# A change to a kernel

A Trainium2 kernel in raw Bass. Each change is traced through the code before it is run; then its result is given, and at the end why.

## The inputs

From the reference program:

~~~python
D_MODEL = 1024
BATCH = 1
SEQ = 256
DEPTH = 1
MIX_WIDTH = D_MODEL
HEAD_DIM = 64
A_WIDTH = D_MODEL // 4
B_WIDTH = D_MODEL // 2
C_WIDTH = D_MODEL // 4
A_HEADS = A_WIDTH // HEAD_DIM
B_HEADS = B_WIDTH // HEAD_DIM
C_GROUPS = C_WIDTH // HEAD_DIM
IN_COLS = 2 * A_WIDTH + 3 * B_WIDTH + 2 * C_WIDTH
CHUNK = 128
MOBA_BLOCK = 256
MOBA_TOPK = 3
Q_BLK = 64
CONV_WIDTH = 31
MEM_LEN = 256
X_HEADS = 4
X_HEAD_DIM = D_MODEL // X_HEADS
D_FF = 4 * D_MODEL
EPS = 1e-6
DEPTH_2 = 2
N_MIXERS = 3
GRID_W = 64
Q_BLOCK = 128
D_FF_2 = 2816
FFN_RES = 0.5
DIFF_HEAD_DIM = 64
DIFF_HEADS = D_MODEL // (2 * DIFF_HEAD_DIM)
ROPE_THETA = 500000.0
ROPE_DIMS = DIFF_HEAD_DIM // 4
NA_HEAD_DIM = 64
NA_HEADS = D_MODEL // NA_HEAD_DIM
NA_WIN_H = 8
NA_WIN_W = 16
GQA_HEAD_DIM = 64
GQA_Q_HEADS = D_MODEL // GQA_HEAD_DIM
GQA_KV_HEADS = GQA_Q_HEADS // 4
AXIAL_THETA = 10000.0
N_A = len(range(0, DEPTH_2, N_MIXERS))
N_B = len(range(1, DEPTH_2, N_MIXERS))
_drawn_inputs = setup_inputs
def setup_inputs(seed=0):
    out = dict(first_inputs(seed))
    for name, value in second_inputs(seed + 1).items():
        if name != "x":
            out[name + "_2"] = value
    return out
def setup_inputs(seed=0):
    import zlib
    import numpy as np
    out = dict(_drawn_inputs(seed))
    spreads = {}
    factors = {'gate_ln_g': 10.465,
     'gate_ln_b': 21.841,
     'b_s': 16.519,
     'conv_gn_b': 12.221,
     'na_rpb_2': 5.675,
     'b_dw': 3.172,
     'conv_gn_g': 2.922,
     'diff_lambda_2': 2.835}
    for name, (base, spread) in spreads.items():
        noise = np.random.default_rng([zlib.crc32(name.encode()), seed]).standard_normal(out[name].shape)
        drawn = base * np.exp(spread * noise) if base else spread * noise
        out[name] = __import__('jax').numpy.asarray(drawn.astype(out[name].dtype))
    for name, factor in factors.items():
        out[name] = (out[name] * factor).astype(out[name].dtype)
    return out
~~~

## The kernel

This version passes the check below. Parts that the changes do not touch are left out, as marked.

~~~python
from collections import namedtuple
from contextlib import ExitStack
import numpy as np
import concourse.bass as bass
from concourse import mybir
F32 = mybir.dt.float32
F32R = mybir.dt.float32r
ACT = mybir.ActivationFunctionType
ALU = mybir.AluOpType
AX_X = mybir.AxisListType.X
P = 128
D = 1024
S = 256
KT = D // P
TT = S // P
EPS = 1e-6
NRAW = 7
NHI = 4
CH = 2048
FF1, FF2 = 4096, 2816
FAR = 1e30
FAR_MORE = 1e8
def attention(kind, units, fill):
    order = {"cross": "S0 .1 P2 W3 M0 Q2 .2 E0 N1 O3 .3 .4", "diff": "O5 S0 W3 P2 .1 M0 A3 Q2 .2 E0 N1 B3 .3 .4 Z4"}[kind]
    words = []
    for s in range(units + {"cross": 3, "diff": 5}[kind]):
        parts = [part.strip() for part in fill.get(s, "|||").split("|")]
        for token in order.split():
            if token[0] == ".":
                words.append(parts[int(token[1:]) - 1])
            elif 0 <= s - int(token[1:]) < units:
                words.append(f"{token[0]}{s - int(token[1:])}")
    return " ".join(words) + " "
def attention_pairs(pairs, fill):
    words = []
    for s in range(pairs + 2):
        parts = [part.strip() for part in fill.get(s, "|||").split("|")]
        now, last, out = s < pairs, 0 <= s - 1 < pairs, s >= 2
        words += [f"W{s - 2}"] * out + [f"P{2 * s - 2}"] * last + [f"S{s}"] * now + [parts[0]] + [f"P{2 * s - 1}"] * last
        words += [f"O{s - 2}"] * out + [f"Q{2 * s - 2} Q{2 * s - 1}"] * last + [parts[1]]
        words += [f"{name}{2 * s} {name}{2 * s + 1}" for name in "MEN"] * now + parts[2:]
    return " ".join(words) + " "
HEAD_GLU = ("ga0.0 add1 s gb0.0 gain1 s ua0.0 turn1 sq1 ub0.0 G0.0 H0.0 ga0.1 s gb0.1 G0.1 s ua0.1 s "
            "ub0.1 H0.1 s ")
BLOCK_GLU = ("ga{b} s T{a} gb{b} G{b}.0 G{b}.1 s ua{b} s ub{b} H{b}.0 H{b}.1 s da{a} s db{a} s ")
LAST_GLU = ("ma5.0 T4 ma5.1 s mb5.0 G5.0 H5.0 mb5.1 G5.1 H5.1 s da4.0 T5 db4.0 d5.0 ")
GLU = HEAD_GLU + "".join(BLOCK_GLU.format(a=b - 1, b=b) for b in range(1, 5)) + LAST_GLU
HEAD_RELU = ("ua0.0 add1 s ub0.0 gain1 s ua1.0 turn1 sq1 ub1.0 G0.0 H0.0 ua0.1 s ub0.1 G0.1 H0.1 s ua1.1 T0 s "
             "ub1.1 G1.0 H1.0 G1.1 H1.1 s da0 s db0 s ")
BLOCK_RELU = "ua{b} s T{a} ub{b} G{b}.0 H{b}.0 G{b}.1 H{b}.1 s da{a} s db{a} s "
RELU = (HEAD_RELU + "".join(BLOCK_RELU.format(a=b - 1, b=b) for b in range(2, 7)) +
        "ua7 s T6 ub7 G7.0 H7.0 G7.1 H7.1 s da6.0 T7 db6.0 da7.0 db7.0 ")
HEAD_QK = ("qa0.0 add1 s qb0.0 gain1 s sq1 rq0.0 ka0.0 turn1 kb0.0 tq0.0 rk0.0 qa0.1 s qb0.1 tk0.0 rq0.1 s ka0.1 "
           "tq0.1 kb0.1 rk0.1 s s va0.0 tk0.1 va0.1 h ")
PLAN = {
    "moba": ("g0 s a0 glu u0 mem s consts s lambda taps0 w0 s s gate_norm taps1 K0 s taps2 K1 s gate_scale taps3 K2 s "
             "taps4 K3 s mix taps5 Va0 s mix_raw taps6 Vb0 s taps7 Va1 s Vb1 s conv_mean mix_out conv_sq q0 s conv_var "
             "k0 s conv_root va0 s vb0 " +
             attention_pairs(4, {0: "||h|q1", 1: "||l|k1", 2: "||h l|o0.0", 3: "||h l conv_out|o0.1", 4: "o1.0||h l|o1.1",
                                 5: "||h l|o3.0"}) +
             "o2.0 post0 gain0 o3.1 o2.1a sq0 turna0 o2.1b post2 turnb0"),
    "cross": ("qa0.0 add1 s qb0.0 gain1 s sq1 rq0.0 qc0.0 turn1 qd0.0 tq0.0 rq1.0 qa0.1 s qb0.1 tq1.0 rq0.1 s qc0.1 "
              "tq0.1 h qd0.1 rq1.1 exp " +
              attention("cross", 4, {0: "tq1.1|||", 4: "||l h|o0.0", 5: "||l|o0.1", 6: "||h l|o1.0"}) +
              "o2.0 o3.0 post0 gain0 o1.1 h l o2.1 o3.1a sq0 turna0 o3.1b post2 turnb0"),
    "relu": RELU + "post0 gain0 da6.1 s db6.1 s da7.1 db7.1a sq0 turna0 db7.1b post2 turnb0",
    "glu0": GLU + "post0 gain0 da4.1 s db4.1 d5.1a sq0 turna0 d5.1b post2 turnb0",
    "diff": (HEAD_QK +
             attention("diff", 8, {0: "||l|vb0 rv0", 1: "||h l|qc0 qd0.0 rq1.0", 2: "|||qd0.1 rq1.1 h l kc0.0 tq1 kc0.1",
                                   3: "|||kd0.0 rk1.0 kd0.1 h tk1.0 rk1.1 l vc0.0 tk1.1 h vc0.1", 4: "||h l|vd0.0",
                                   5: "||l|vd0.1 rv1", 6: "||h|o0.0", 7: "|||o0.1", 8: "l h|||o1.0", 9: "l||h|o1.1a",
                                   10: "|||o1.1b", 11: "l|||o2.0a"}) +
             "h l o2.0b o3.0 post0 gain0 o2.1 o3.1a sq0 turna0 o3.1b post2 turnb0"),
    "glu1": GLU + "post0 gain0 da4.1 s db4.1 d5.1a sq0 turna0 d5.1b post2 turnb0",
    "glu2": GLU + "post0 gain0 da4.1 s db4.1 d5.1a sq0 turna0 d5.1b post2 turnb0",
    "near": (HEAD_QK +
             attention_pairs(8, {0: "||l|vb0 rv0", 1: "||h|qc0 qd0.0 rq1.0", 2: "||h l|qd0.1 rq1.1 kc0.0 tq1 kc0.1",
                                 3: "||l|kd0.0 rk1.0 h kd0.1 rk1.1 tk1.0 l vc0.0 h tk1.1", 4: "||h l|vc0.1 vd0.0",
                                 5: "||h l|vd0.1 rv1 o0.0", 6: "||h l|o0.1", 7: "||h l|o1.0", 8: "o1.1||h l|o2.0a",
                                 9: "||l|o2.0b"}) +
             "o3.0 post0 gain0 o2.1 o3.1a sq0 turna0 o3.1b post2 turnb0"),
    "glu3": GLU + "post0 da4.1 db4.1 d5.1 end1",
}
STAGES = list(PLAN)
FFN = ("relu", "glu0", "glu1", "glu2", "glu3")
IN_ROWS = [letter + part for letter in "qkv" for part in "abcd"]
CHUNK_NAMES = {"moba": "g a u w K Va Vb q k va vb o".split(), "relu": "ua ub da db".split(),
               "cross": IN_ROWS + ["o"], "diff": IN_ROWS + ["o"], "near": IN_ROWS + ["o"]}
GLU_NAMES = "ga gb ua ub da db ma mb d".split()
N_NORMS = len(STAGES)
TURN_HALVES = {"turn": (0, 1), "turna": (0,), "turnb": (1,)}
VALUES = ("Va", "Vb", "va", "vb")
Word = namedtuple("Word", "name digit half part c n first done at")
def read_plans():
    plans, chunks, c_next = {}, [], 0
    for at, kind in enumerate(STAGES):
        names = CHUNK_NAMES.get(kind, GLU_NAMES)
        seen, n_next, words = {}, 0, []
        for text in PLAN[kind].split():
            part = "ab".index(text[-1]) if "." in text and text[-1] in "ab" else None
            text = text if part is None else text[:-1]
            text, half = (text[:-2], int(text[-1])) if "." in text else (text, None)
            name = text.rstrip("0123456789")
            digit = int(text[len(name):] or 0)
            c = n = None
            first = done = False
            if name in names:
                first, done = (name, digit) not in seen, half != 0 and part != 0
                if first:
                    seen[name, digit] = c_next, n_next
                    chunks.append((kind, name, digit))
                    c_next += 1
                    n_next += kind == "moba" and name != "o" and name not in VALUES
                c, n = seen[name, digit]
            words.append(Word(name, digit, half, part, c, n, first, done, at))
        plans[kind] = words
    return plans, chunks
WORDS, CHUNKS = read_plans()
N_CHUNKS = len(CHUNKS)
AT_CHUNK = {key: c for c, key in enumerate(CHUNKS)}
LAST = [max(c for c, key in enumerate(CHUNKS) if key[0] == kind) for kind in STAGES]
LANDED = [16 * sum(2 if CHUNKS[i][1] in ("ma", "mb") else 1 for i in range(c % NRAW, c + 1, NRAW)) for c in range(N_CHUNKS)]
FIRST = [min(c for c, key in enumerate(CHUNKS) if key[0] == kind) for kind in STAGES]
ATT = {
    "moba": dict(units=8, u0=0, e0=0, pairs=True, scale=0.125, parts=1),
    "cross": dict(units=4, u0=8, e0=4, pairs=False, scale=1.0 / 16, parts=1),
    "diff": dict(units=8, u0=12, e0=8, pairs=False, scale=0.125, parts=2),
    "near": dict(units=16, u0=20, e0=16, pairs=True, scale=0.125, parts=1),
}
B0 = {"relu": 0, "glu0": 8, "glu1": 14, "glu2": 20, "glu3": 26}
GROUPS = {kind: [(w.name[0], "abcd".index(w.name[1]) // 2) for w in WORDS[kind] if w.first and w.name[1:] in ("a", "c")]
          for kind in ("cross", "diff", "near")}
QK0 = {"cross": 0, "diff": 2, "near": 6}
VV0 = {"diff": 0, "near": 2}
def number_of(letter, digit):
    return [w.n for w in WORDS["moba"] if (w.name, w.digit) == (letter, digit)][0]
def group_at(kind, letter, nb):
    g = GROUPS[kind].index((letter, nb))
    same = [i for i, other in enumerate(GROUPS[kind][:g + 1]) if (other[0] == "v") == (letter == "v")]
    return g, (VV0 if letter == "v" else QK0)[kind] + len(same)
OUT_ORDER = {kind: [w.digit for w in WORDS[kind] if w.name == "o" and w.first] for kind in ATT}
N_SMALL = 14
LAM_INIT = 0.8 - 0.6 * float(np.exp(-0.3 * 0))
def shape_tables():
# ... lines 145 to 160 left out
    window = np.tile(np.where(inside, 0.0, FAR).astype(np.float32), (2, 1))
# ... lines 162 to 164 left out
TABLE_COLS = 2 * P + 4 * 16 + 64 + 4
def build(nc, w, table, out):
    with ExitStack() as ctx:
        def sb(name, shape, dt=F32):
            return ctx.enter_context(nc.sbuf_tensor(name, shape, dt))
        def sem(name):
            return ctx.enter_context(nc.semaphore(name))
# ... lines 172 to 199 left out
        rows = gain[:, 1, :].rearrange("p (t n) -> p t n", t=TT)
        gate, hraw, dump = att_bias, prob, probT
        expd = t1[:, :, :]
        ws_raw = att_bias[:, 0, :].rearrange("p (h t) -> p h t", h=4)
        tab = sb("tab", [P, TABLE_COLS])
        ident = tab[:, 0:P]
        group_mean = tab[:, P:2 * P]
        cos = tab[:, 2 * P:2 * P + 32].rearrange("p (t d) -> p t d", t=TT)
        sin = tab[:, 2 * P + 32:2 * P + 64].rearrange("p (t d) -> p t d", t=TT)
        window = tab[:, 2 * P + 64:2 * P + 128]
        by_slope = tab[:, 2 * P + 128:TABLE_COLS]
        q_scale = sb("q_scale", [P, 2])
        par_rows = kT[0:68, 1, 0:P]
        par = sb("par", [P, 68])
        lam_rows = kT[:, 0, :].rearrange("p (a b) -> p a b", a=4)
        sub_gain = sb("sub_gain", [P, P])
        lam = sb("lam", [P, 8])
        minus_half = sb("minus_half", [P, 2])
        ssq = sb("ssq", [P, 64, 2])
        rstd = sb("rstd", [P, 64])
        neg_top = sb("neg_top", [P, 2, 4])
        denom = sb("denom", [P, 2, 4])
        inv_denom = sb("inv_denom", [P, 2, 4])
        ln_s = sb("ln_s", [P, 8])
        rope_t = att_bias[:, 1, :]
        sub_dump = att_bias[:, 1, 256:256 + P]
        sub_out = att_bias[:, 0, :].rearrange("p (a s) -> p a s", a=2)
        gated_u = sub_out[:, :, :].rearrange("p a s -> p (a s)")
        sub_stat = sb("sub_stat", [P, 2, 4])
        sub_eps = sb("sub_eps", [P, 4, 2])
        eps_col = sb("eps_col", [P, 1])
        first_gain, ones = t1[0:1, 0, :], t1[0:1, 1, 0:P]
        mem_rows = big[:, CH:2 * CH].rearrange("p (t d) -> p t d", t=TT)
        ps = ctx.enter_context(nc.psum_tensor("ps", [P, 8, 512], F32))
        landed = [sem(f"chunk_landed_{s}") for s in range(NRAW)]
        hi_done, lo_done, used, half_used = sem("hi_done"), sem("lo_done"), sem("chunk_used"), sem("chunk_half_used")
        gains_in = [sem("gain_post_in"), sem("gain_pre_in")]
        x_in = [sem(f"x_in_{t}") for t in range(TT)]
        mem_in, tab_in, small_in = sem("mem_in"), sem("tab_in"), sem("small_in")
        first_gain_in, ident_in, ones_set, gain_rows, first_hi, first_lo = (
            sem(n) for n in ("first_gain_in", "ident_in", "ones_set", "gain_rows", "first_hi", "first_lo"))
        bias_in, out_done = sem("bias_in"), sem("out_done")
        masked, const_set = sem("ws_masked"), sem("const_set")
        par_T, par_ready = sem("par_transposed"), sem("par_ready")
        y_bank, sq_post, r_post, y_scaled, x_new = (sem(n) for n in ("y_bank", "sq_post", "r_post", "y_scaled", "x_new"))
        sq_pre, r_pre, normed, turned, h_hi, h_lo = (sem(n) for n in ("sq_pre", "r_pre", "normed", "turned", "h_hi", "h_lo"))
        b_evac, vm_evac = sem("b_evac"), sem("values_evac")
        rows_out, rope_done, rows_turned, qk_evac, v_evac = (
            [sem(f"{n}_{t}") for t in range(TT)] for n in ("rows_out", "rope_done", "rows_turned", "qk_evac", "v_evac"))
        q_scaled = sem("q_scaled")
        gate_done, hraw_done, hid_turned, hid_hi, hid_lo = (
            sem(n) for n in ("gate_done", "hraw_done", "hid_turned", "hid_hi_done", "hid_lo_done"))
        s_ready, m_ready, e_ready, p_ready, t_ready, pt_ready, o_ready, o_hi, o_lo = (
            sem(n) for n in ("scores_ready", "max_ready", "exp_ready", "prob_ready", "probT_turned", "probT_ready",
                             "out_ready", "out_hi", "out_lo"))
        sub_sq_done, sub_r, sub_on, sub_turned = (sem(n) for n in ("sub_sq", "sub_r", "sub_on", "sub_turned"))
        v_centered, v_sq, v_r, v_normed, mix_ready, ya_raw, glu_ready, conv_done = (
            sem(n) for n in ("v_centered", "v_sq", "v_r", "v_normed", "mix_ready", "ya_raw", "glu_ready", "conv_done"))
        cm_ready, c_centered, c_sq, c_var, c_root, c_norm, c_silu, yc_hi, yc_lo, ya_hi, ya_lo = (
            sem(n) for n in ("conv_mean", "conv_centered", "conv_sq", "conv_var", "conv_root", "conv_norm",
                             "conv_silu", "yc_hi", "yc_lo", "ya_hi", "ya_lo"))
        lam_dot, lam_exp, lam_ready, bias_masked = sem("lam_dot"), sem("lam_exp"), sem("lam_ready"), sem("bias_masked")
        dve_link, act_link, pool_link = sem("dve_link"), sem("act_link"), sem("pool_link")
        def linker(eng, link_sem):
            count = [0]
            def link(ins):
                count[0] += 1
                ins.then_inc(link_sem, 1)
                eng.wait_ge(link_sem, count[0])
            return link
        def row_bcast(ap, n):
            return bass.AP(ap.tensor, ap.offset, [[0, P], [1, n]])
        def hi_part(c):
            return w_hi[:, c % NHI, :]
        def lo_part(c):
            return w_lo[:, c % NRAW, :]
        def first_half(chunk, n):
            return chunk.rearrange("p (k n) -> p k n", k=KT)[:, :, P * n:P * n + P]
        def b_bank(n):
            return ps[:, n % 2, :]
        def values_bank(word, t):
            return ps[:, (6 if word.name[0] == "v" or word.digit else 4) + t, :]
        def group_bank(g, t):
            return ps[:, 2 * (g % 2) + t, :]
        def score_bank(kind, u, part):
            return ps[:, 4 + (part if kind == "diff" else u % 2), :]
        def keys_of(kind, t):
            return P if kind == "moba" and t == 0 else S
        def turned_at(kind, kt, t):
            return 256 * kt + t * P - (P if kind == "moba" and kt else 0)
        PT_BANK, OUT_BANK = 6, 7
        def out_bank(kind, u):
            other = (kind == "cross" and u % 2) or (kind == "diff" and u in (5, 7))
            return ps[:, 4 if other else OUT_BANK, :]
        def turn_bank(n, t, b):
            return ps[:, 5 + 2 * b if n >= 2 else 4 + 2 * t + b, :]
        def up_bank(kind, b, t):
            return ps[:, (4 + 2 * (b % 2) if kind == "relu" else 6) + t, :]
        def hid_tiles(kind, b):
            return range(4 * (b % 2), 4 * (b % 2) + (2 if kind != "relu" and b == 5 else 4))
        def norm_at(word):
            if word.name == "end":
                return 1, word.at, None
            j = word.at - (word.digit == 1)
            return min(word.digit, 1), j, j + 2 if j < N_NORMS - 1 else None
        half = {3: 0.5, 5: 0.5, 6: 0.5, 8: 0.5}
        post_gains = [w["post_mix_g"][0], w["post_x_g"][0], w["post_ffn_g"][0]] + [
            w["norm_g_2"][layer, j] for layer in range(2) for j in (1, 3, 5)]
        pre_gains = [w["pre_mix_g"][0], w["mem_g"][0], w["pre_x_g"][0], w["pre_ffn_g"][0]] + [
            w["norm_g_2"][layer, j] for layer in range(2) for j in (0, 2, 4)]
        def wcols(m, c0, n, k0=0, kn=KT):
            return m[k0 * P:(k0 + kn) * P, c0:c0 + n].rearrange("(k p) n -> p k n", p=P)
        def wrows(m, r0):
            return m[r0:r0 + 256, :].rearrange("(k p) n -> p k n", p=P)
        block = ctx.enter_context(nc.Block())
        @block.sync
        def _(sp):
            def load(c, src, dims=KT):
                slot = c % NRAW
                if c >= NRAW:
                    sp.wait_ge(used, c - NRAW + 1)
                dst = raw[:, slot, :].rearrange("p (k n) -> p k n", k=dims)
                if len(src) == 1:
                    sp.dma_start(dst, src[0]).then_inc(landed[slot], 16)
                else:
                    for i, part in enumerate(src):
                        sp.dma_start(dst[:, :, 256 * i:256 * i + 256], part).then_inc(landed[slot], 16)
            def load_pre_gain(n):
                if n >= 2:
                    sp.wait_ge(normed, 2 * TT * n)
                if n >= 3 and STAGES[n - 2] in GROUPS:
                    kind = STAGES[n - 2]
                    for t in range(TT):
                        sp.wait_ge(rows_turned[t], QK0[kind] + sum(letter != "v" for letter, _ in GROUPS[kind]))
                sp.dma_start(gain[:, 1, :], row_bcast(pre_gains[n], D)).then_inc(gains_in[1], 16)
            def load_post_gain(j):
                if j:
                    sp.wait_ge(y_scaled, 2 * TT * j)
                sp.dma_start(gain[:, 0, :], row_bcast(post_gains[j], D)).then_inc(gains_in[0], 16)
            def load_mem():
                load_pre_gain(1)
                sp.dma_start(mem_rows, w["mem"][0].rearrange("(t p) d -> p t d", p=P)).then_inc(mem_in, 16)
            def load_small():
                sp.dma_start(tab[:, P:TABLE_COLS], table[:, P:TABLE_COLS]).then_inc(tab_in, 16)
                small = [
                    (ws_raw, w["w_s"][0].rearrange("h t s -> t h s")),
                    (par_rows[0:62, :], w["w_dw"][0].rearrange("k (i p) -> (k i) p", p=P)),
                    (par_rows[62:64, :], w["b_dw"][0].rearrange("(i p) -> i p", p=P)),
                    (par_rows[64:66, :], w["conv_gn_g"][0].rearrange("(i p) -> i p", p=P)),
                    (par_rows[66:68, :], w["conv_gn_b"][0].rearrange("(i p) -> i p", p=P)),
                    (sub_gain[:, :], row_bcast(w["diff_subln_2"][0], P)),
                    (ln_g, row_bcast(w["gate_ln_g"][0], 256)),
                    (ln_b, row_bcast(w["gate_ln_b"][0], 256)),
                    (lam_rows[:, :, :].rearrange("p a b -> p (a b)"), row_bcast(w["diff_lambda_2"][0, 0], 256)),
                    (dist, table[:, TABLE_COLS:TABLE_COLS + 512])]
                bs = w["b_s"][0]
                for odd in range(2):
                    for c in range(TT):
                        small.append((b_mix[64 * odd:64 * odd + 64, :, c * P:(c + 1) * P],
                                      bass.AP(bs.tensor, bs.offset + odd * P, [[0, 64], [2 * P, 2], [1, P]])))
                assert len(small) == N_SMALL
                for dst, src in small:
                    sp.dma_start(dst, src).then_inc(small_in, 16)
# ... lines 363 to 418 left out
            def load_bias(p):
                rpb = w["na_rpb_2"]
                r, c = p // 64, p % 64
                pool.dma_start(bias[p:p + 1], bass.AP(rpb.tensor, (5 - r) * 31 + 15 - c, [[465, 16], [31, 6], [1, 64]])
                               ).then_inc(bias_in, 16)
            def inverse_root(dst, src, ready, count, done):
                pool.wait_ge(ready, count)
                link(pool.tensor_scalar(dst, src, EPS, None, ALU.add))
                pool.tensor_tensor(dst, dst, minus_half[:, 0:1], ALU.pow).then_inc(done, 1)
            def row_root(k, ready, count, done):
                pool.wait_ge(ready, count)
                link(pool.tensor_scalar(rstd[:, k:k + 1], ssq[:, k, 0:1], ssq[:, k, 1:2], EPS, ALU.add, ALU.add))
                pool.tensor_tensor(rstd[:, k:k + 1], rstd[:, k:k + 1], minus_half[:, 0:1], ALU.pow).then_inc(done, 1)
            def pre_root(n, t):
                k = TT * n + t
                row_root(k, sq_pre, 2 * (k + 1), r_pre)
                if n >= 2 and STAGES[n - 1] in GROUPS:
                    pool.wait_ge(r_pre, k + 1)
                    pool.tensor_scalar(q_scale[:, t:t + 1], rstd[:, k:k + 1], -ATT[STAGES[n - 1]]["scale"], None,
                                       ALU.mult).then_inc(q_scaled, 1)
# ... lines 439 to 479 left out
        def _(act):
# ... lines 481 to 483 left out
            def split():
                c = next_chunk[0]
                next_chunk[0] += 1
                if c >= N_CHUNKS:
                    return
                act.wait_ge(landed[c % NRAW], LANDED[c])
                if c >= NHI:
                    act.wait_ge(used, c - NHI + 1)
                act.copy(hi_part(c), raw[:, c % NRAW, :]).then_inc(hi_done, 1)
            def split_first(n):
                if n == 0:
                    act.wait_ge(landed[0], 16)
                ins = act.copy(first_half(hi_part(0), n), first_half(raw[:, 0, :], n))
                ins.then_inc(first_hi, 1)
                if n:
                    next_chunk[0] = 1
            def square(src, b, acc, done, count):
                if dumped[b] is not None:
                    act.wait_ge(*dumped[b])
                act.activation(dump[:, b, :], src, ACT.Square, scale=1.0 / 32, accum_out=acc).then_inc(done, 1)
                dumped[b] = (done, count)
            def squares(n, src, src_ready):
                for t in range(TT):
                    for b in range(2):
                        src_ready(t, b)
                        to = (2 * CH, 0)[n] + t * D + 512 * b
                        act.activation(big[:, to:to + 512], src[:, t, 512 * b:512 * b + 512], ACT.Square, scale=1.0 / 32,
                                       accum_out=ssq[:, TT * n + t, b:b + 1]).then_inc(sq_pre, 1)
            def turned_hi(n, t, dst, halves=(0, 1)):
                for b in halves:
                    act.wait_ge(turned, 4 * n + 2 * t + b + 1)
                    act.copy(dst[0][:, 4 * b:4 * b + 4, t * P:(t + 1) * P],
                             turn_bank(n, t, b).rearrange("p (k s) -> p k s", k=4)).then_inc(h_hi, 1)
# ... lines 517 to 533 left out
            def unit_word(kind, part, u):
# ... lines 535 to 557 left out
                if part == "A":
# ... lines 559 to 561 left out
                    for t in range(TT):
                        if u or t:
                            act.wait_ge(sub_sq_done, TT * u + t)
                        act.activation(sub_dump, out_bank(kind, u)[:, t * P:(t + 1) * P], ACT.Square,
# ... lines 566 to 578 left out
            def other_step(name):
# ... lines 580 to 584 left out
                if name == "conv_sq":
                    act.wait_ge(c_centered, 1)
                    act.activation(glu_a, sig, ACT.Square).then_inc(c_sq, 1)
                if name == "conv_root":
                    act.wait_ge(c_var, 1)
                    act.wait_ge(const_set, 2)
                    act.activation(glu_a, ps[:, 3, :], ACT.Sqrt, bias=eps_col[:, 0:1]).then_inc(c_root, 1)
                if name == "conv_out":
                    act.wait_ge(c_norm, 1)
                    for i in range(2):
# ... lines 595 to 609 left out
            def values_out(word):
                dst = vv if word.name[0] == "v" else vm
                for t in range(TT):
                    act.wait_ge((half_used, used)[t], word.c + 1)
                    act.copy(dst[:, t, 512 * word.digit:512 * word.digit + 512], values_bank(word, t)).then_inc(vm_evac, 1)
            def product_out(name, digit, n):
                bank = b_bank(n)
# ... lines 617 to 693 left out
            for kind in STAGES:
                for word in WORDS[kind]:
                    if word.name in ("h", "s"):
                        split()
                    elif word.name in ("post", "sq", "end") or word.name in TURN_HALVES:
                        norm_word(word)
                    elif kind in FFN and word.name in ("G", "T"):
# ... lines 701 to 713 left out
        def _(dve):
            link = linker(dve, dve_link)
            next_chunk = [0]
            def split():
                c = next_chunk[0]
                next_chunk[0] += 1
                if c >= N_CHUNKS:
                    return
                dve.wait_ge(hi_done, c)
                dve.tensor_tensor(lo_part(c), raw[:, c % NRAW, :], hi_part(c), ALU.subtract).then_inc(lo_done, 1)
            def split_first(n):
                dve.wait_ge(first_hi, n + 1)
                dve.tensor_tensor(first_half(lo_part(0), n), first_half(raw[:, 0, :], n), first_half(hi_part(0), n),
                                  ALU.subtract).then_inc(first_lo, 1)
                if n:
                    next_chunk[0] = 1
            def gain_row(n, src, t, b):
                half_row = slice(512 * b, 512 * b + 512)
                dve.wait_ge(x_new, 2 * (TT * (n - 2) + t) + b + 1)
                if t == 0 and b == 0:
                    dve.wait_ge(gains_in[1], 16 * n)
                dve.tensor_tensor(t1[:, t, half_row], src[:, t, half_row], gain[:, 1, half_row],
                                  ALU.mult).then_inc(normed, 1)
# ... lines 737 to 750 left out
            def turned_lo(n, t, dst, halves=(0, 1)):
                for b in halves:
                    dve.wait_ge(h_hi, 4 * n + 2 * t + b + 1)
                    part = (slice(None), slice(4 * b, 4 * b + 4), slice(t * P, (t + 1) * P))
                    dve.tensor_tensor(dst[1][part], turn_bank(n, t, b).rearrange("p (k s) -> p k s", k=4),
                                      dst[0][part], ALU.subtract).then_inc(h_lo, 1)
            def scale_y(j, t):
                for b in range(2):
                    half_row = slice(512 * b, 512 * b + 512)
                    dve.wait_ge(sq_post, 2 * (TT * j + t) + b + 1)
                    if t == 0 and b == 0:
                        dve.wait_ge(gains_in[0], 16 * (j + 1))
                    dve.scalar_tensor_tensor(t1[:, t, half_row], ps[:, 2 * t + b, :], half.get(j, 1.0),
                                             gain[:, 0, half_row], ALU.mult, ALU.mult).then_inc(y_scaled, 1)
            def add_y(j, t, b):
                k = 32 + TT * j + t
                dve.wait_ge(r_post, TT * j + t + 1)
                half_row = slice(512 * b, 512 * b + 512)
                dve.wait_ge(y_scaled, 2 * (TT * j + t) + b + 1)
                dve.scalar_tensor_tensor(x[:, t, half_row], t1[:, t, half_row], rstd[:, k:k + 1],
                                         x[:, t, half_row], ALU.mult, ALU.add).then_inc(x_new, 1)
            def norm_word(word):
                t, j, n = norm_at(word)
                if word.name in ("post", "end"):
                    scale_y(j, t)
                if word.name == "add" or n is None:
                    for b in range(2):
                        add_y(j, t, b)
# ... lines 779 to 793 left out
            for t in range(TT):
                first_rows(1, mem_rows, t)
            def conv_taps(k0, k1):
                for k in range(k0, k1):
                    for i in range(2):
                        acc = sig[:, 256 * i:256 * i + 256]
                        tap = par[:, 2 * k + i:2 * k + i + 1]
                        if k == 0:
                            dve.tensor_scalar(acc, conv_in[:, i, 0:S], tap, par[:, 62 + i:63 + i],
                                              ALU.mult, ALU.add).then_inc(conv_done, 1)
                        else:
                            dve.wait_ge(conv_done, 2 * (k - 1) + i + 1)
                            dve.scalar_tensor_tensor(acc, conv_in[:, i, k:k + S], tap, acc,
                                                     ALU.mult, ALU.add).then_inc(conv_done, 1)
            def other_step(name, digit):
# ... lines 809 to 827 left out
                if name == "conv_mean":
                    dve.wait_ge(cm_ready, 1)
                    dve.tensor_tensor(sig, sig, ps[:, 2, :], ALU.subtract).then_inc(c_centered, 1)
                if name == "conv_root":
                    dve.wait_ge(c_root, 1)
                    link(dve.reciprocal(glu_a, glu_a))
                    dve.tensor_tensor(sig, sig, glu_a, ALU.mult).then_inc(c_norm, 1)
                if name == "conv_out":
                    dve.wait_ge(yc_hi, 1)
                    dve.tensor_tensor(yT[1][:, 6:8, :], glu_a.rearrange("p (a s) -> p a s", a=2), yT[0][:, 6:8, :],
# ... lines 838 to 859 left out
            def lambda_word():
                for j in range(2):
                    dve.tensor_tensor_reduce(lam_rows[:, 2 * j, :], lam_rows[:, 2 * j, :],
                                             lam_rows[:, 2 * j + 1, :], 1.0, 0.0, ALU.mult, ALU.add,
                                             lam[:, j:j + 1]).then_inc(lam_dot, 1)
                dve.wait_ge(lam_exp, 1)
                link(dve.tensor_tensor(lam[:, 5:6], lam[:, 3:4], lam[:, 2:3], ALU.subtract))
                link(dve.tensor_scalar(lam[:, 4:5], lam[:, 5:6], LAM_INIT, None, ALU.subtract))
# ... lines 868 to 916 left out
                def sub_norm(u):
                    dve.wait_ge(sub_r, u + 1)
                    if u >= 2:
                        dve.wait_ge(sub_turned, u - 1)
                    for t in range(TT):
                        ins = dve.scalar_tensor_tensor(sub_out[:, u % 2, t * P:(t + 1) * P],
                                                       out_bank(kind, u)[:, t * P:(t + 1) * P],
                                                       sub_stat[:, u % 2, 2 + t:3 + t], sub_gain[:, :],
                                                       ALU.mult, ALU.mult)
                    ins.then_inc(sub_on, 1)
                def out_lo(e):
                    dve.wait_ge(o_hi, a["e0"] + e + 1)
                    if kind == "diff":
                        tiles, src = slice(e, e + 1), ps[:, PT_BANK, 0:256].rearrange("p (a s) -> p a s", a=1)
                    elif kind == "cross":
                        tiles, src = slice(2 * e, 2 * e + 2), out_bank(kind, e).rearrange("p (a s) -> p a s", a=2)
                    else:
                        tile = (2 if kind == "moba" else 0) + e
                        tiles, src = slice(tile, tile + 1), ps[:, OUT_BANK, 0:256].rearrange("p (a s) -> p a s", a=1)
                    dve.tensor_tensor(yT[1][:, tiles, :], src, yT[0][:, tiles, :], ALU.subtract).then_inc(o_lo, 1)
# ... lines 937 to 976 left out
            for kind in STAGES:
                for word in WORDS[kind]:
                    if word.name in ("l", "s"):
                        split()
                    elif word.name in ("post", "add", "gain", "end") or word.name in TURN_HALVES:
                        norm_word(word)
                    elif kind in FFN and word.name in ("H", "T"):
# ... lines 984 to 993 left out
        def _(pe):
            h_seen, lo_seen = [0], [0]
            def transposed(src, word, bank):
                wh, wl = (m(word.c).rearrange("p (k n) -> p k n", k=KT) for m in (hi_part, lo_part))
                for n in halves_of(word):
                    o = bank[:, 256 * n:256 * n + 256]
                    for k in range(KT):
                        hi, lo = wh[:, k, P * n:P * n + P], wl[:, k, P * n:P * n + P]
                        pe.matmul(o, hi, src[0][:, k, :], start=(k == 0), stop=False)
                        pe.matmul(o, hi, src[1][:, k, :], start=False, stop=False)
                        ins = pe.matmul(o, lo, src[0][:, k, :], start=False, stop=(k == KT - 1))
                    finish(ins, word, n)
            def in_rows(src, tiles, word, width, o, t, nb, first, last):
                wh, wl = (m(word.c).rearrange("p (k n) -> p k n", k=len(tiles)) for m in (hi_part, lo_part))
                cols = slice(width * nb, width * nb + width)
                for i, k in enumerate(tiles):
                    hi, lo = (m[:, k, t * P:(t + 1) * P] for m in src)
                    pe.matmul(o, hi, wh[:, i, cols], start=first and i == 0, stop=False)
                    pe.matmul(o, hi, wl[:, i, cols], start=False, stop=False)
                    ins = pe.matmul(o, lo, wh[:, i, cols], start=False, stop=last and i == len(tiles) - 1)
                return ins
            def turn(n, t, halves=(0, 1)):
                if n >= 2 and t:
                    pe.wait_ge(h_lo, 4 * n + 2)
                for b in halves:
                    pe.wait_ge(normed, 2 * (TT * n + t) + b + 1)
                    for k in range(4):
                        rows_in, to = t1[:, t, P * (4 * b + k):P * (4 * b + k) + P], turn_bank(n, t, b)[:, k * P:(k + 1) * P]
                        ins = pe.transpose(to, rows_in, ident)
                    ins.then_inc(turned, 1)
            def unit_word(kind, part, u):
                a = ATT[kind]
                u0, parts = a["u0"], a["parts"]
                def head_scores(head, o, t):
                    rows, keys = slice(64 * (head % 2), 64 * (head % 2) + 64), keys_of(kind, t)
                    return pe.matmul(o[:, 256 * t:256 * t + keys], qT[rows, head // 2, t * P:(t + 1) * P],
                                     kT[rows, head // 2, 0:keys], start=True, stop=True)
# ... lines 1031 to 1043 left out
                def scores_pair(p):
                    if p:
                        pe.wait_ge(m_ready, u0 + 2 * p)
                    for t in range(TT):
                        for head in (2 * p, 2 * p + 1):
                            ins = head_scores(head, score_bank(kind, head, 0), t)
                            if t == TT - 1:
                                ins.then_inc(s_ready, 1)
# ... lines 1052 to 1088 left out
                def weigh_pair(p):
# ... lines 1090 to 1093 left out
                    if kind == "moba":
                        steps = [(0, P, 0, True, True), (P, S, 0, True, False), (P, S, 1, False, True)]
                    for i, (q0, q1, kt, first, last) in enumerate(steps):
                        for head in (2 * p, 2 * p + 1):
                            rows = slice(64 * (head % 2), 64 * (head % 2) + 64)
                            col = turned_at(kind, kt, q0 // P)
                            ins = pe.matmul(ps[rows, OUT_BANK, q0:q1], vv[:, kt, 64 * head:64 * head + 64],
                                            probT[:, head % 2, col:col + q1 - q0], start=first, stop=last)
                            if i == len(steps) - 1:
                                ins.then_inc(o_ready, 1)
                def turn_result(u):
                    pe.wait_ge(sub_on, u + 1)
                    pe.wait_ge(pt_ready, u0 + min(u + 3, a["units"]))
                    if u:
                        pe.wait_ge(o_lo, a["e0"] + u)
                    for t in range(TT):
                        ins = pe.transpose(ps[:, PT_BANK, t * P:(t + 1) * P],
                                           sub_out[:, u % 2, t * P:(t + 1) * P], ident)
                    ins.then_inc(sub_turned, 1)
                in_part = u // (a["units"] // (4 if a["pairs"] else 2))
                if part == "S":
                    if kind == "moba":
                        pe.wait_ge(vm_evac, 2 * TT)
                        pe.wait_ge(b_evac, max(number_of("q", in_part), number_of("k", in_part)) + 1)
                    else:
                        for t in range(TT):
                            pe.wait_ge(qk_evac[t], max(group_at(kind, letter, in_part)[1]
                                                       for letter in ("q" if kind == "cross" else "qk")))
                if part == "W" and kind == "moba":
                    pe.wait_ge(vm_evac, 3 * TT)
                if part == "W" and kind in VV0:
                    for t in range(TT):
                        pe.wait_ge(v_evac[t], group_at(kind, "v", in_part)[1])
                if a["pairs"]:
                    {"S": scores_pair, "P": turn_prob, "W": weigh_pair}[part](u)
                else:
                    {"S": scores, "P": turn_prob, "W": weigh_values, "Z": turn_result}[part](u)
            def other_step(name):
                if name == "mem":
                    for t in range(TT):
                        turn(1, t)
                    pe.wait_ge(tab_in, 16)
                if name == "consts":
                    pe.wait_ge(small_in, 16 * N_SMALL)
                    pe.transpose(ps[:, 2, 0:68], par_rows[:, :], ident[0:68, 0:68]).then_inc(par_T, 1)
                    pe.wait_ge(masked, 1)
                    for h in range(4):
                        ins = pe.transpose(ps[:, 3, h * P:(h + 1) * P], ws_raw[:, h, :], ident)
                    ins.then_inc(par_T, 1)
                if name == "conv_mean":
                    pe.wait_ge(ya_raw, 1)
                    pe.wait_ge(conv_done, 62)
                    pe.matmul(ps[:, 2, :], group_mean, sig, start=True, stop=True).then_inc(cm_ready, 1)
                if name == "conv_var":
                    pe.wait_ge(c_sq, 1)
                    pe.matmul(ps[:, 3, :], group_mean, glu_a, start=True, stop=True).then_inc(c_var, 1)
                if name == "mix":
                    pe.wait_ge(v_normed, TT)
                    for h in range(4):
                        for t in range(TT):
                            rows = slice(64 * (h % 2), 64 * (h % 2) + 64)
                            col = 256 * (h // 2) + t * P
                            ins = pe.matmul(ps[rows, 2, col:col + P], va[:, t, 64 * h:64 * h + 64], wsT[:, h, :],
                                            start=True, stop=True)
                    ins.then_inc(mix_ready, 1)
            def h_ready(n, t, b):
                count = 4 * n + 2 * t + b + 1
                if count > h_seen[0]:
                    pe.wait_ge(h_lo, count)
                    h_seen[0] = count
            def chunk_ready(c):
                if c > lo_seen[0]:
                    pe.wait_ge(lo_done, c)
                    lo_seen[0] = c
            def finish(ins, word, t):
                ins.then_inc((half_used, used)[t], 1)
            def halves_of(word):
                return (0, 1) if word.half is None else (word.half,)
            def first_product(word):
                for n in range(2):
                    o = b_bank(0)[:, 256 * n:256 * n + 256]
                    wh, wl = first_half(hi_part(0), n), first_half(lo_part(0), n)
                    if n == 0:
                        pe.wait_ge(h_hi, 4)
                    pe.wait_ge(first_hi, n + 1)
                    for k in range(KT):
                        pe.matmul(o, wh[:, k, :], hT[0][:, k, :], start=(k == 0), stop=False)
                    if n == 0:
                        for b in range(2):
                            h_ready(0, 1, b)
                    for k in range(KT):
                        pe.matmul(o, wh[:, k, :], hT[1][:, k, :], start=False, stop=False)
                    pe.wait_ge(first_lo, n + 1)
                    for k in range(KT):
                        ins = pe.matmul(o, wl[:, k, :], hT[0][:, k, :], start=False, stop=(k == KT - 1))
                    finish(ins, word, n)
            def projection(word):
                name, n = word.name, word.n
                if name in VALUES:
                    half = name[1] == "b"
                    if name == "va":
                        pe.wait_ge(vm_evac, 2 * TT)
                    for t in range(TT):
                        src, norm = (yT, 1) if name[0] == "V" else (hT, 0)
                        for b in range(2):
                            h_ready(norm, t, b)
                        finish(in_rows(src, range(4 * half, 4 * half + 4), word, 512, values_bank(word, t), t, 0, not half, half),
                               word, t)
                    return
                if n == 0:
                    first_product(word)
                    return
                if word.first and n >= 2:
                    pe.wait_ge(b_evac, n - 1)
                src, norm = (yT, 1) if name == "K" else (hT, 0)
                for b in range(2):
                    h_ready(norm, 1, b)
                bank = b_bank(n)
                if name == "w":
                    for t in halves_of(word):
                        finish(in_rows(src, range(KT), word, 256, bank[:, 256 * t:256 * t + 256], t, 0, True, True), word, t)
                else:
                    transposed(src, word, bank)
            def group_product(kind, word):
                letter, i = word.name[0], "abcd".index(word.name[1])
                g, _ = group_at(kind, letter, i // 2)
                for t in halves_of(word):
                    h_ready(word.at + 1, t, i % 2)
                    if i % 2 == 0 and g == 1:
                        pe.wait_ge(y_scaled, 2 * TT * word.at)
                    if i % 2 == 0 and g >= 2:
                        letter_before, nb_before = GROUPS[kind][g - 2]
                        pe.wait_ge((v_evac if letter_before == "v" else qk_evac)[t],
                                   group_at(kind, letter_before, nb_before)[1])
                    tiles = range(4 * (i % 2), 4 * (i % 2) + 4)
                    finish(in_rows(hT, tiles, word, 512, group_bank(g, t), t, 0, i % 2 == 0, i % 2 == 1), word, t)
            def turn_group(kind, word):
                g, count = group_at(kind, word.name[1], word.digit)
                for t in halves_of(word):
                    if kind == "diff":
                        pe.wait_ge(rope_done[t], count - QK0["diff"])
                    else:
                        pe.wait_ge(rows_out[t], count)
                    for i in range(4):
                        cols = slice(i * P, i * P + P)
                        ins = pe.transpose(group_bank(g, t)[:, cols], rows[:, t, cols], ident)
                    ins.then_inc(rows_turned[t], 1)
            def up(kind, word):
                b, beta = word.digit, B0[kind] + word.digit
                first, last = word.name[1] == "a", word.name[1] == "b"
                for t in halves_of(word):
                    h_ready(word.at + 1, t, int(last))
                    if first and kind == "relu" and b >= 2:
                        pe.wait_ge(hid_lo, TT * (beta - 2) + t + 1)
                    if first and kind != "relu" and b >= 1:
                        if word.name[0] in "gm":
                            pe.wait_ge(gate_done, TT * (beta - 1) + t + 1)
                        else:
                            pe.wait_ge(hid_lo, TT * (beta - 1) + t + 1)
                    o = ps[:, 4 + t, :] if word.name[0] in "gm" else up_bank(kind, b, t)
                    finish(in_rows(hT, range(4 * last, 4 * last + 4), word, 512, o, t, 0, first, last), word, t)
            def hidden_turn(kind, word):
                b, beta = word.digit, B0[kind] + word.digit
                for t in range(TT):
                    pe.wait_ge(hraw_done, TT * beta + t + 1)
                    if kind != "relu" and b == 5:
                        pe.wait_ge(hid_lo, TT * (beta - 1) + t + 1)
                    for i in range(len(hid_tiles(kind, b))):
                        cols = slice(i * P, i * P + P)
                        ins = pe.transpose(up_bank(kind, b, t)[:, cols], hraw[:, t, cols], ident)
                    ins.then_inc(hid_turned, 1)
            def into_y(word, tiles, first, last, ready):
                for t in halves_of(word):
                    ready(t)
                    for nb in range(2) if word.part is None else (word.part,):
                        ins = in_rows(yT, tiles, word, 512, ps[:, 2 * t + nb, :], t, nb, first, last)
                        if last and nb == 0:
                            ins.then_inc(y_bank, 1)
                    if word.part != 0:
                        finish(ins, word, t)
            def down(kind, word):
                b, beta = word.digit, B0[kind] + word.digit
                tiles = hid_tiles(kind, b)
                tiles = tiles if len(tiles) == 2 else tiles[2:] if word.name == "db" else tiles[:2]
                into_y(word, tiles, word.name in ("da", "d") and b == 0, word.c == LAST[word.at],
                       lambda t: pe.wait_ge(hid_lo, TT * beta + t + 1))
            def out_product(kind, word):
                digit, order = word.digit, OUT_ORDER[kind].index(word.digit)
                def ready(t):
                    if order == 0 and kind != "moba":
                        letter, nb = GROUPS[kind][t - 2]
                        for half in range(TT):
                            pe.wait_ge((v_evac if letter == "v" else qk_evac)[half], group_at(kind, letter, nb)[1])
                if order == 0 and word.first and kind == "moba":
                    pe.wait_ge(b_evac, 12)
                    pe.wait_ge(c_root, 1)
                    pe.wait_ge(ya_lo, 1)
                if word.first:
                    if kind == "moba" and digit in (0, 3):
                        if digit == 3:
                            pe.wait_ge(yc_lo, 1)
                    elif kind == "moba":
                        pe.wait_ge(o_lo, 2 * digit)
                    elif kind == "cross":
                        pe.wait_ge(o_lo, ATT[kind]["e0"] + digit + 1)
                    else:
                        pe.wait_ge(o_lo, ATT[kind]["e0"] + 2 * digit + 2)
                into_y(word, range(2 * digit, 2 * digit + 2), order == 0, order == 3, ready)
            pe.wait_ge(ones_set, 1)
            pe.wait_ge(first_gain_in, 16)
            for b in range(2):
                ins = pe.matmul(ps[:, b, :], ones, first_gain[:, 512 * b:512 * b + 512], start=True, stop=True)
            ins.then_inc(gain_rows, 1)
            pe.wait_ge(ident_in, 16)
            for t in range(TT):
                turn(0, t)
            for kind in STAGES:
                for word in WORDS[kind]:
                    if word.c is not None:
                        chunk_ready(word.c)
                    if word.name in TURN_HALVES:
                        t, _, n = norm_at(word)
                        turn(n, t, TURN_HALVES[word.name])
                    elif kind in FFN and word.name == "T":
                        hidden_turn(kind, word)
                    elif kind in ATT and word.name in ("S", "P", "W", "Z"):
                        unit_word(kind, word.name, word.digit)
                    elif word.name in ("tq", "tk"):
                        turn_group(kind, word)
                    elif word.c is None:
                        if kind == "moba":
                            other_step(word.name)
                    elif word.name == "o":
                        out_product(kind, word)
                    elif kind == "moba":
                        projection(word)
                    elif word.name in IN_ROWS and kind in GROUPS:
                        group_product(kind, word)
                    elif word.name[0] == "d":
                        down(kind, word)
                    else:
                        up(kind, word)
_UNUSED = ("gqa_w_in_2", "gqa_w_out_2", "gqa_qk_norm_2")
def kernel(**inputs):
    import concourse.bacc as bacc
    from concourse.bass_utils import run_bass_kernel_spmd
    nc = bacc.Bacc("TRN2", target_bir_lowering=False, num_devices=1)
    arrays, w = {}, {}
    for name, value in inputs.items():
        if name in _UNUSED:
            continue
        arrays[name] = np.ascontiguousarray(value)
        w[name] = nc.dram_tensor(name, arrays[name].shape, mybir.dt.from_np(arrays[name].dtype),
                                 kind="ExternalInput").ap()
    arrays["shape_tables"] = shape_tables()
    table = nc.dram_tensor("shape_tables", arrays["shape_tables"].shape, F32, kind="ExternalInput").ap()
    out = nc.dram_tensor("result", [1, S, D], F32, kind="ExternalOutput").ap()
    build(nc, w, table, out)
    r = run_bass_kernel_spmd(nc, [arrays], core_ids=[0])
    return r.results[0]["result"]
~~~

## The check

Each version is built for the chip and then run in the instruction-level simulator with its race detector on. The run must end, and the outputs must be finite and agree with the reference within bounds. A version can fail by a data race, a semaphore race, a deadlock, NaN or inf, wrong values, a read of memory that it has not written, or a refusal by the build. The simulator fills memory that was never written with NaN and refuses most reads of bytes that still belong to an earlier tile. The race detector takes semaphore waits and drains, with what follows from them, as order. Queue order serves between TensorE's matmuls and transposes, except in the row-tile case below; on another engine it does not order a compute instruction's write after an earlier compute instruction's read, whatever the distance. It also counts as data races, when nothing orders them, two engines on one PSUM bank and 32-partition quadrant, reads included; two matmuls from different row tiles of one tiling mode into one bank and quadrant; and two Pool instructions in which different Q7 cores both read or both write the same 16 partitions, the cores being counted from each operand's start partition. A wait on an engine's compute instruction covers its earlier compute instructions. Most reads of SBUF or PSUM bytes last written under another tensor's name are refused, padding included.

## Change 1, to the kernel above

~~~diff
--- before.py
+++ after.py
@@ -55,8 +55,8 @@
 PLAN = {
     "moba": ("g0 s a0 glu u0 mem s consts s lambda taps0 w0 s s gate_norm taps1 K0 s taps2 K1 s gate_scale taps3 K2 s "
              "taps4 K3 s mix taps5 Va0 s mix_raw taps6 Vb0 s taps7 Va1 s Vb1 s conv_mean mix_out conv_sq q0 s conv_var "
-             "k0 s conv_root va0 s vb0 " +
-             attention_pairs(4, {0: "||h|q1", 1: "||l|k1", 2: "||h l|o0.0", 3: "||h l conv_out|o0.1", 4: "o1.0||h l|o1.1",
+             "k0 s conv_root " +
+             attention_pairs(4, {0: "||s|va0 vb0", 1: "||h l|q1 k1", 2: "||h l|o0.0", 3: "||h l conv_out|o0.1", 4: "o1.0||h l|o1.1",
                                  5: "||h l|o3.0"}) +
              "o2.0 post0 gain0 o3.1 o2.1a sq0 turna0 o2.1b post2 turnb0"),
     "cross": ("qa0.0 add1 s qb0.0 gain1 s sq1 rq0.0 qc0.0 turn1 qd0.0 tq0.0 rq1.0 qa0.1 s qb0.1 tq1.0 rq0.1 s qc0.1 "
~~~

### Trace

1. The diff, in order.
 - Prefix line: `va0 s vb0` leaves the end of the "moba" prefix. This touches PE products into `values_bank`, ACT's `values_out` into `vv`, `vm_evac`, `half_used`, `used`, and one `split`.
 - Fill 0: `"||h|q1"` becomes `"||s|va0 vb0"`.
 - Fill 1: `"||l|k1"` becomes `"||h l|q1 k1"`. This touches `b_bank`, `b_evac` and the split order.

2. Expansion of `attention_pairs(4, ...)`.
 - Before, s=0: `va0 s vb0 S0 M0 E0 N0 M1 E1 N1 h q1`. s=1: `P0 S1 P1 Q0 Q1 M2 E2 N2 M3 E3 N3 l k1`.
 - After, s=0: `S0 M0 E0 N0 M1 E1 N1 s va0 vb0`. s=1: `P0 S1 P1 Q0 Q1 M2 E2 N2 M3 E3 N3 h l q1 k1`.

3. Do the chunk numbers move? First uses run g0=0, a0=1, u0=2, w0=3, K0..K3=4..7, Va0=8, Vb0=9, Va1=10, Vb1=11, q0=12, k0=13, va0=14, vb0=15, q1=16, k1=17, o0=18. The order is unchanged, and so are the n values: q0=8, k0=9, q1=10, k1=11. `LANDED` stays the same too.

4. Can the moved splits starve or deadlock? With chunk 0 handled by `split_first` and chunks 1 and 2 split ahead of the words, the 15 word splits reach chunk 17 by the `s` after k0.
 - The new `s`, word split 16, splits chunk 18 and ACT waits for `used` >= 15, which is va0 finished; PE's va0 does not wait for that split.
 - `h` of s=1 splits 19 at `used` >= 16 (vb0), and `l` gives its low part; 16 and 17, for q1 and k1, are split by the `s` after q0 and after k0. PE asks `lo_done` 16 and 17.
 - The next `h l` splits 20 at `used` >= 17 (q1) before `o0.0`. Nothing cycles.

5. Do q1 and k1 back to back clash? q1 (n=10) uses bank 0 and waits `b_evac` >= 9, so q0 is out. k1 (n=11) uses bank 1 and waits `b_evac` >= 10, so k0 is out. S2 has `in_part` 2 // 2 = 1 and asks `b_evac` >= 12. Its PE position is after k1, so that count can arrive. Part of `product_out` is left out, but the printed counts agree.

6. Are S0 and the values' entry guarded? S0 waits `vm_evac` >= 2 * TT = 4, which releases banks 4 and 5 (Va0/Vb0) as well as 6 and 7 (Va1/Vb1). `va0` repeats the same wait and then writes `ps[:, 6 + t, :]`, banks 6 and 7; the scores of heads 0 and 1 are in banks 4 and 5. No overlap there.

7. Who empties banks 6 and 7, and when? `values_out` waits `(half_used, used)[t] >= 16` (vb0 is chunk 15), then does `act.copy(dst[:, t, ...], values_bank(word, t))`, raising `vm_evac` to 5 and 6. Next users: `W0` has `pe.wait_ge(vm_evac, 3 * TT)` = 6, so it may write `OUT_BANK` 7 and read `vv` safely. That closes bank 7 and `vv`.

8. Bank 6 is also `PT_BANK`, the target of `P0`. Does anything hold P0 until ACT has read bank 6 at t=0? The dispatcher gives "P" no `vm_evac` wait: only "S" (4) and "W" (6) have one, and W0 comes two steps later. The body of `turn_prob` is partly left out. The dependence its input demands is N0 (or, for a pair, N1), fed by E0/E1.

9. Before the change that dependence was enough: the ACT copies of va/vb preceded E0 in ACT's queue, and a wait on an engine's compute instruction covers its earlier compute instructions. So E0 -> N0 -> P0 carried the copies. Now ACT's order is E0, E1, split 16 (the 16th word split, of chunk 18), copy of bank 6, copy of bank 7. Completion of E0 or E1 says nothing about the later copies. Even a wait for both heads of the pair is too early.

10. Run it: PE finishes vb0 t=0, `half_used` releases the bank 6 copy; PE continues with vb0 t=1 in bank 7 and then P0, writing transposed probabilities to bank 6 on the same partitions. ACT may still be in the split or in that copy. The Trainium skill's PSUM page says a TensorE write and a ScalarE read of one bank and quadrant collide, without arbitration. P0 could also overwrite the values before they reach `vv`. The order between copy and transpose is missing on every schedule, whichever lands first.

11. Weighing: splits, chunk numbers, b banks, bank 7 and `vv` hold. The one fault on the printed lines is ACT's read of bank 6 against PE's P0 write, open unless an unseen line of `turn_prob` waits for `vm_evac` 6. Wrong values would be a consequence, but the detector meets the unordered pair first. The forecast is a data race on PSUM bank 6.

Verdict before the run: it fails with a data race (chance of passing: 6 in 100).

### Result

The version failed with a data race.

~~~text
PsumBankConflict: PSUM bank conflict (core 0): PE WRITE(ps) and the earlier Activation READ(ps) both use PSUM bank 6, partitions 0-31, and nothing orders them: the earlier instruction is Activation instruction #65 and engine PE is only synchronized with Activation instructions through #61.
Prior Instruction I-1210 : ACT TensorCopy wait:S[chunk_half_used]>=16 out=[dt.float32@vv_set:[[2048, 128], [1, 512]]] in=[dt.float32@ps_set+3072:[[4096, 128], [1, 512]]]  update:S[values_evac]++1
Current Instruction I-5537 :  PE Matmult wait:S[prob_ready]>=1 out=[dt.float32@ps_set+3072:[[4096, 128], [1, 128]]] in=[dt.float32@tab_set:[[388, 128], [1, 128]], dt.float32@prob_set:[[1024, 128], [1, 128]]] start_tensor_calc=True stop_tensor_calc=True is_transpose=True tile_size=(128, 128) tile_position=(0, 0) 
~~~

## Trying a fix

Steps 8 to 10 found this fault. I-1210, ACT #65, is the `values_out` copy of bank 6 (`chunk_half_used` 16); I-5537 is P0's transpose, whose `prob_ready` 1 covers ACT only through #61. P0 needs `vm_evac` 6, the count W0 already uses.

~~~diff
--- before.py
+++ after.py
@@ -1120,5 +1120,5 @@
                             pe.wait_ge(qk_evac[t], max(group_at(kind, letter, in_part)[1]
                                                        for letter in ("q" if kind == "cross" else "qk")))
-                if part == "W" and kind == "moba":
+                if part in ("P", "W") and kind == "moba":
                     pe.wait_ge(vm_evac, 3 * TT)
                 if part == "W" and kind in VV0:
~~~

P0 now follows both `vv` copies, since Va, Vb and va/vb raise `vm_evac` by two each and reach 6. PE finishes vb0 before that wait, and ACT's split 16 likely needs only q0, so no cycle appears on the printed lines. Later P words repeat a satisfied wait. The moved order of q1 and k1, or a left-out line of `product_out` or `turn_prob`, could still show a second fault. Chance of passing: 88 in 100.

The patched version passed the check.

The run confirms that `vm_evac` 6 ahead of P0 cures the race; the patched version was not run on a chip. Count 5 already covers bank 6, so P0 gives up overlap with the bank 7 copy. Moving `va0 vb0` ahead of E0 is another place, not run. "Va, Vb and va/vb" should read digit 0, digit 1 and va0/vb0. Split 16 needs not "only q0": it takes chunk 18, waits for `used` >= 15 (va0), and also waits for `landed`.

## Why change 1 failed

The rule is the check's: two engines on one PSUM bank and quadrant need order, reads included. Before the change the `va0`/`vb0` words stood ahead of S0, so ACT's copies preceded the exponentials and P0's wait for the probabilities carried them.

A chip is exposed too (not run): the Trainium skill's PSUM page gives a TensorE write against a ScalarE read as a hardware collision with wrong data.

The trace in hindsight. The forecast was right. Steps 8 to 10 decided it.

Step 2 is false at "S0 M0 E0 N0 M1 E1 N1" and "M2 E2 N2 M3 E3 N3": the join over "MEN" gives M0 M1 E0 E1 N0 N1 and M2 M3 E2 E3 N2 N3. Step 9's "E0, E1, split 16" (the 16th word split, of chunk 18) is the right order.

Step 8 is false at "W0 comes two steps later": P0 is at s=1 and W0 at s=2, one step.

Steps 8 and 11 left open the hidden body of `turn_prob`; the message settles it with `prob_ready` >= 1, and the patched version passes once P waits for `vm_evac` 6.

To carry over. When evacuation copies are moved behind another phase on their engine's queue, list each later access of another engine to the same banks and quadrants, and check that some wait at or ahead of it, directly or through other engines, still reaches those copies. A wait that reaches only an instruction ahead of the copies on their engine does not cover them.
